# A change to a kernel

A Trainium2 kernel in Tile. Each change is traced through the code before it is run; then its result is given, and at the end why.

## The inputs

From the reference program:

~~~python
D_MODEL = 1024
BATCH = 1
SEQ = 2048
DEPTH = 1
N_MEM = 256
CONV_WIDTH = D_MODEL // 2
CONV_KERNEL = 31
RET_WIDTH = D_MODEL - CONV_WIDTH
RET_HEADS = 4
RET_HEAD_DIM = RET_WIDTH // RET_HEADS
RET_CHUNK = 128
ROPE_BASE = 10000.0
IN_COLS = 2 * CONV_WIDTH + 4 * RET_WIDTH
SPLITS = (CONV_WIDTH, 2 * CONV_WIDTH, 2 * CONV_WIDTH + RET_WIDTH,
          2 * CONV_WIDTH + 2 * RET_WIDTH, 2 * CONV_WIDTH + 3 * RET_WIDTH)
XATTN_HEADS = 4
XATTN_HEAD_DIM = D_MODEL // XATTN_HEADS
D_FF = 4 * D_MODEL
LN_EPS = 1e-5
DN_ALPHA = (2.0 * DEPTH) ** 0.25
DN_BETA = (8.0 * DEPTH) ** -0.25
kernel_name = "deepnorm_conformer_retention_hybrid"
_first_inputs = setup_inputs
_narrow_inputs = setup_inputs
~~~

The reference program's inputs, by name, type and shape:

~~~text
x: float32 [1, 2048, 1024]
mem: float32 [1, 256, 1024]
w_in: float32 [1, 1024, 3072]
conv_w: float32 [1, 31, 512]
conv_b: float32 [1, 512]
conv_ln_g: float32 [1, 512]
conv_ln_b: float32 [1, 512]
ret_gn_g: float32 [1, 512]
ret_gn_b: float32 [1, 512]
w_out: float32 [1, 1024, 1024]
ln1_g: float32 [1, 1024]
ln1_b: float32 [1, 1024]
w_xq: float32 [1, 1024, 1024]
w_xk: float32 [1, 1024, 1024]
w_xv: float32 [1, 1024, 1024]
w_xo: float32 [1, 1024, 1024]
ln2_g: float32 [1, 1024]
ln2_b: float32 [1, 1024]
w_up: float32 [1, 1024, 4096]
w_down: float32 [1, 4096, 1024]
ln3_g: float32 [1, 1024]
ln3_b: float32 [1, 1024]
~~~

## The kernel

This version passes the check below. Parts that the changes do not touch are left out, as marked.

~~~python
import math
from contextlib import ExitStack
import numpy as np
import concourse.bass as bass
import concourse.tile as tile
from concourse import mybir
from concourse.masks import make_identity
from concourse._compat import with_exitstack
F32 = mybir.dt.float32
F32R = mybir.dt.float32r
AF = mybir.ActivationFunctionType
ALU = mybir.AluOpType
PSUM = bass.MemoryType.PSUM
P = 128
D = 1024
S = 2048
KT = D // P
T = 1024
NH = S // T
CW = 512
TAPS = 31
HEADS = 4
HD = 128
NMEM = 256
XH = 4
DFF = 4096
FT = DFF // P
NBLK = FT // 4
EPS = 1e-5
ALPHA = 2.0 ** 0.25
BUFS = {"V": 3, "X": 16, "Ya": 10, "Yb": 6, "Z": 8, "R": 4, "B": 2, "Ha": 2, "Hb": 3, "Hc": 3}
@with_exitstack
def hybrid_layer(ctx: ExitStack, tc: tile.TileContext, a: dict, out: bass.AP):
# ... lines 34 to 36 left out
    def follow(ins, other):
        tc.add_manual_dep(ins.ins, other.ins.name,
                          mybir.DependencyInfo(mybir.DependencyClass.NoSync, mybir.DependencyReason.DATA),
                          reason="order as written")
    class Engine:
        def __init__(self, eng, kind):
            self.eng, self.kind, self.last = eng, kind, None
        def __getattr__(self, name):
            fn = getattr(self.eng, name)
            def op(*args, **kw):
                ins = fn(*args, **kw)
                if ordered[self.kind]:
                    if self.last is not None:
                        follow(ins, self.last)
                    self.last = ins
                return ins
            return op
    pe = Engine(nc.tensor, "pe")
    dve, act, pool = (Engine(e, "rest") for e in (nc.vector, nc.scalar, nc.gpsimd))
    scratch = ctx.enter_context(tc.tile_pool(name="scratch", bufs=1, space=bass.MemoryType.DRAM))
    cu_d = scratch.tile([4, P, S], F32, name="cu_d")
    rt_d = scratch.tile([4, P, S], F32, name="rt_d")
    x1_d = scratch.tile([S, D], F32, name="x1_d")
    x2_d = scratch.tile([S, D], F32, name="x2_d")
    xo_d = [scratch.tile([P, 7, 4, 512], F32, name=f"xo_d{h}") for h in range(NH)]
    h_d = [[scratch.tile([P, 2, 2, 2, 512], F32, name=f"h_d{h}_{b}") for b in range(NBLK)] for h in range(NH)]
    wuo_d = [[scratch.tile([P, 2, 512], F32, name=f"wuo_d{f}_{i}") for i in range(7)] for f in range(FT // 2)]
    wdo_d = [[scratch.tile([P, 2, 512], F32, name=f"wdo_d{f}_{i}") for i in range(7)] for f in range(FT // 2)]
    const = ctx.enter_context(tc.tile_pool(name="const", bufs=1))
    small = ctx.enter_context(tc.tile_pool(name="small", bufs=4))
    slots = ctx.enter_context(tc.tile_pool(name="slots", bufs=1))
    psum = ctx.enter_context(tc.tile_pool(name="psum", bufs=1, space=PSUM))
    def sb(tag, shape, name, dtype=F32):
        return slots.tile(shape, dtype, name=name, tag=tag, bufs=BUFS[tag])
    def pp(name, cols=512):
        return psum.tile([P, cols], F32, name=name, tag="p", bufs=3)
    def pt_(name):
        return psum.tile([P, 512], F32, name=name, tag="t", bufs=1)
    def psm(name, cols=512):
        return psum.tile([P, cols], F32, name=name, tag="s", bufs=2)
    def pw(name):
        return psum.tile([P, 512], F32, name=name, tag="w", bufs=2)
    last_load = [None]
    def load(dst, src):
        i = sp.dma_start(dst, src)
        if last_load[0] is not None:
            follow(i, last_load[0])
        last_load[0] = i
        return i
    ident = const.tile([P, P], F32, name="ident")
    make_identity(nc, ident)
    eps_t = const.tile([P, 1], F32, name="eps_t")
    pool.memset(eps_t, EPS)
    mhalf = const.tile([P, 4], F32, name="mhalf")
    pool.memset(mhalf, -0.5)
    def matmul(ps, lhsT, rhs, start, stop, **kw):
        pe.matmul(ps, lhsT=lhsT, rhs=rhs, start=start, stop=stop, **kw)
    def transpose(dst, src):
        pe.transpose(dst, src, ident)
    def passes(ps, lhi, llo, rhi, rlo, first, last, **kw):
        matmul(ps, lhi, rhi, first, False, **kw)
        matmul(ps, lhi, rlo, False, False, **kw)
        matmul(ps, llo, rhi, False, last, **kw)
    def run(units, hooks):
        hooks = sorted(hooks, key=lambda q: q[0])
        for i, unit in enumerate(units):
            while hooks and hooks[0][0] <= i:
                hooks.pop(0)[1]()
            unit()
        for _, fn in hooks:
            fn()
    def lo_pool(lo, raw, hi):
        shape = raw.shape
        if len(shape) == 2 and shape[1] > 512:
            for o in range(0, shape[1], 512):
                lo_pool(lo[:, o:o + 512], raw[:, o:o + 512], hi[:, o:o + 512])
        elif len(shape) == 3 and shape[1] * shape[2] > 512:
            for o in range(0, shape[1], shape[1] // 2):
                q = slice(o, o + shape[1] // 2)
                pool.tensor_tensor(lo[:, q, :], raw[:, q, :], hi[:, q, :].bitcast(F32), op=ALU.subtract)
        else:
            pool.tensor_tensor(lo, raw, hi.bitcast(F32), op=ALU.subtract)
    def lo_dve(lo, raw, hi):
        dve.tensor_tensor(lo, raw, hi.bitcast(F32), op=ALU.subtract)
    def half_stats(src, st, i):
        if st is None:
            st = small.tile([P, 2, 6], F32, name="st", tag="st")
        dve.bn_stats(st[:, i, :], src[:, i * 512:(i + 1) * 512])
        return st
    def mean_rstd(src, width, st=None):
        n = width // 512
        if st is None:
            for i in range(n):
                st = half_stats(src, st, i)
        mv = small.tile([P, 2], F32, name="mv", tag="mv")
        dve.bn_aggr(mv, st[:, :n, :])
        rs = small.tile([P, 1], F32, name="rs", tag="rs")
        pool.tensor_tensor(rs, mv[:, 1:2], eps_t, op=ALU.add)
        pool.tensor_tensor(rs, rs, mhalf[:, :1], op=ALU.pow)
        return mv, rs
    def norm(z, st=None):
        norm_late(z, st)()
    def norm_late(z, st=None):
        mv, rs = mean_rstd(z, D, st)
        nb = small.tile([P, 1], F32, name="nb", tag="nb")
        pool.tensor_scalar(nb, mv[:, 0:1], rs, -1.0, op0=ALU.mult, op1=ALU.mult)
        return lambda: act.activation(z, z, AF.Identity, scale=rs, bias=nb)
    def affine(z, g, b, dst, cut=512):
        for eng, sl in ((dve, slice(0, cut)), (pool, slice(cut, 1024)))[:1 if cut == D else 2]:
            eng.tensor_tensor(z[:, sl], z[:, sl], g[:, sl], op=ALU.mult)
            eng.tensor_tensor(z[:, sl], z[:, sl], b[:, sl], op=ALU.add)
        return sp.dma_start(dst, z)
    def layer_norm(z, g, b, dst):
        norm(z)
        return affine(z, g, b, dst)
    def layer_norm_last(z, g, b, dst, st):
        mv, rs = mean_rstd(z, D, st)
        nb = small.tile([P, 1], F32, name="nb", tag="nb")
        pool.tensor_scalar(nb, mv[:, 0:1], rs, -1.0, op0=ALU.mult, op1=ALU.mult)
        sl = slice(704, 1024)
        act.activation(z[:, sl], z[:, sl], AF.Identity, scale=rs, bias=nb)
        pool.tensor_tensor(z[:, sl], z[:, sl], g[:, sl], op=ALU.mult)
        pool.tensor_tensor(z[:, sl], z[:, sl], b[:, sl], op=ALU.add)
        for q in (slice(0, 352), slice(352, 704)):
            dve.scalar_tensor_tensor(z[:, q], z[:, q], mv[:, 0:1], g[:, q], op0=ALU.subtract, op1=ALU.mult)
            dve.scalar_tensor_tensor(z[:, q], z[:, q], rs, b[:, q], op0=ALU.mult, op1=ALU.add)
            sp.dma_start(dst[:, q], z[:, q])
        act.dma_start(dst[:, sl], z[:, sl])
    convw = const.tile([P, 4, TAPS], F32, name="convw")
    convb = const.tile([P, 4], F32, name="convb")
    halo = const.tile([P, 4, TAPS - 1], F32, name="halo")
    mask = const.tile([P, P], F32, name="mask")
    vsc = const.tile([P, HEADS], F32, name="vsc")
    epsn = const.tile([P, HEADS], F32, name="epsn")
    gng = const.tile([P, HEADS], F32, name="gng")
    gnb = const.tile([P, HEADS], F32, name="gnb")
    def load_consts():
        load(convw, a["conv_w"])
        load(convb, a["conv_b"])
        load(mask, a["mask"])
        load(vsc, a["vsc"])
        load(epsn, a["epsn"])
        load(gng, a["ret_gn_g"])
        load(gnb, a["ret_gn_b"])
        dve.tensor_scalar(convw, convw, 0.5, None, op0=ALU.mult)
        dve.tensor_scalar(gng, gng, 0.5, None, op0=ALU.mult)
        dve.tensor_scalar(gnb, gnb, 0.5, None, op0=ALU.mult)
    pending = []
    turn = [0]
    def pump(n):
        for _ in range(n):
            if not pending:
                return
            turn[0] += 1
            q = pending[turn[0] % min(2, len(pending))]
            q.pop(0)()
            if not q:
                pending.remove(q)
    def taps(n, units):
        return [((2 * i + 1) * units // (2 * n), lambda: pump(1)) for i in range(n)]
    def queue_conv(h, c, tb, u):
        state = {}
        o = tb * 512
        def first():
            state["acc"] = pw("cacc")
            dve.tensor_scalar(state["acc"], u[:, o:o + 512], convw[:, c, 0:1], convb[:, c:c + 1],
                              op0=ALU.mult, op1=ALU.add)
        def tap(k):
            dve.scalar_tensor_tensor(state["acc"], u[:, o + k:o + k + 512], convw[:, c, k:k + 1],
                                     state["acc"], op0=ALU.mult, op1=ALU.add)
        def last():
            tap(TAPS - 1)
            ev = sb("Z", [P, 512], "cev")
            act.copy(ev, state["acc"])
            t0 = h * T + o
            sp.dma_start(cu_d[c, :, t0:t0 + 512], ev)
# ... lines 213 to 215 left out
    def raw_ahead(upto):
        while fed[0] < min(upto, len(feed)):
            feed[fed[0]].append(feed[fed[0]][0]())
            fed[0] += 1
    def split_next():
        raw_ahead(fed[1] + 4)
        _, split, raw = feed[fed[1]]
        fed[1] += 1
        split(raw)
    def feed_x(h, tb, k):
        def go():
            raw = sb("R", [P, 2, 512], "xraw")
            t0 = h * T + tb * 512
            load(raw, a["xT"][:, k:k + 2, t0:t0 + 512])
            return raw
        def split(raw):
            hi = sb("X", [P, 2, 512], "xhi", F32R)
            lo = sb("X", [P, 2, 512], "xlo", F32R)
            act.copy(hi, raw)
            (lo_pool if h else lo_dve)(lo, raw, hi)
            xall.setdefault((h, tb), []).append((hi, lo))
        feed.append([go, split])
    def feed_w(i, k):
        def go():
            raw = sb("R", [P, 2, 384], "wraw")
            _, c, part = groups[i]
            load(raw, a["w_in"][c + 4 * part][:, k:k + 2, :])
            return raw
        def split(raw):
            hi = sb("Ya" if k < 6 else "Yb", [P, 2, 384], "whi", F32R)
            lo = sb("Ya" if k < 4 else "Yb", [P, 2, 384], "wlo", F32R)
            act.copy(hi, raw)
            lo_pool(lo, raw, hi)
            wq.setdefault(i, []).append((hi, lo))
        feed.append([go, split])
    def feed_out(k):
        def go():
            raw = sb("R", [P, D], "worw")
            load(raw, a["w_out"][k])
            return raw
        def split(raw):
            hi = sb("X", [P, D], "wohi", F32R)
            lo = sb("X", [P, D], "wolo", F32R)
            act.copy(hi, raw)
            (lo_dve if k < 4 and k % 2 else lo_pool)(lo, raw, hi)
            wout[k] = (hi, lo)
        feed.append([go, split])
# ... lines 263 to 265 left out
    def stages():
        cur = later[:]
        later.clear()
        return cur
    def head_tile(h, hd, tt, wg, sg, gn, extra):
# ... lines 271 to 276 left out
        def unit(k):
            xh, xl = xt[k // 2]
            wh, wl = wg[k // 2]
            passes(ps, xh[:, k % 2, tk], xl[:, k % 2, tk], wh[:, k % 2, :], wl[:, k % 2, :], k == 0, k == KT - 1)
# ... lines 281 to 283 left out
        def v4(t):
            return t.rearrange("p (g s d) -> p g s d", g=2, s=2)
        def tab(i):
            return aux[:, i, :].rearrange("p (s d) -> p s d", s=2).unsqueeze(1).broadcast_to([P, 2, 2, 64])
# ... lines 288 to 291 left out
        qkb = sb("Hb", [P, 512], "qkb")
# ... lines 293 to 297 left out
        if j == 0:
            gn["yr"] = sb("B", [P, 2, 512], "yr")
            gn["bst"] = small.tile([P, 4, 6], F32, name="bst", tag="bst")
            gn["mv"] = small.tile([P, 4, 2], F32, name="mv4", tag="mv4")
        yr, bst, mv4 = gn["yr"], gn["bst"], gn["mv"]
        ysb = yr[:, 0, :]
        def s1():
            pt = pt_("pt")
            transpose(pt[:, 0:P], qk[:, 0:P])
            transpose(pt[:, P:2 * P], qk[:, P:2 * P])
            act.copy(qkT, pt[:, 0:256])
            psW = psm("psW", P)
            matmul(psW, qk[:, P:2 * P], vt, True, True)
            if gi == 0:
                act.copy(new, psW)
            else:
                dve.scalar_tensor_tensor(new, old, cd[hd], psW, op0=ALU.mult, op1=ALU.add)
        def s2():
            psS = psm("psS", P)
            matmul(psS, qkT[:, P:2 * P], qkT[:, 0:P], True, True)
            dve.scalar_tensor_tensor(sT, psS, 1.0 / cd[hd], mask, op0=ALU.mult, op1=ALU.mult)
            later.append((2, s3))
        def s3():
# ... lines 321 to 329 left out
            rs4 = small.tile([P, 4], F32, name="rs4", tag="rs4")
# ... lines 331 to 334 left out
        def s4():
            rs4 = gn["rs"]
            for i in range(4):
                y = ysb[:, i * P:(i + 1) * P]
                dve.tensor_scalar(y, y, mv4[:, i, 0:1], rs4[:, i:i + 1], op0=ALU.subtract, op1=ALU.mult)
            later.append((6, s5))
        def s5():
            pyt = pt_("pyt")
            for i in range(4):
                transpose(pyt[:, i * P:(i + 1) * P], ysb[:, i * P:(i + 1) * P])
            r = yr[:, 1, :]
            act.activation(r, pyt, AF.Identity, scale=gng[:, hd:hd + 1], bias=gnb[:, hd:hd + 1])
            tb = tt // 4
            pool.tensor_tensor(r, r, sg[:, tb * 512:(tb + 1) * 512], op=ALU.mult)
            t0 = h * T + tb * 512
            sp.dma_start(rt_d[hd, :, t0:t0 + 512], r)
        later.append((4, s1))
        later.append((8, s2))
    NT = S // P
    wout = {}
    def bcast(tag, names, width):
        t = sb(tag, [P, len(names), width], "bc_" + names[0])
        for i, n in enumerate(names):
            load(t[:, i, :], a[n].partition_broadcast(P))
        return [t[:, i, :] for i in range(len(names))]
    order = [4, 5, 6, 7, 0, 1, 2, 3]
    blk = {}
    ready = {}
    clgb = []
    def load_b(tt):
        if tt % 2 == 0:
            t0 = tt * P
            for nm, src in (("c", cu_d), ("r", rt_d)):
                blk[nm, tt] = blk[nm, tt + 1] = sb("Ya", [P, 4, 256], nm + "blk")
                load(blk[nm, tt], src[:, :, t0:t0 + 256].rearrange("c p t -> p c t"))
        xr = sb("Z", [P, D], "xr")
        load(xr, a["x"][tt * P:(tt + 1) * P, :])
        ready[tt] = [xr]
    def prep_b(tt, bank):
        cblk = blk.pop(("c", tt))
        tk = slice((tt % 2) * P, (tt % 2 + 1) * P)
        pt = bank("bt")
        for c in range(4):
            transpose(pt[:, c * P:(c + 1) * P], cblk[:, c, tk])
        ready[tt] += [pt, *mean_rstd(pt, CW)]
    def prep_b1(tt):
        xr, pt, mv, rs = ready[tt]
        rblk = blk.pop(("r", tt))
        clg, clb = clgb
        tk = slice((tt % 2) * P, (tt % 2 + 1) * P)
        hhi = sb("Yb", [P, KT, P], "hhi", F32R)
        hlo = sb("Yb", [P, KT, P], "hlo", F32R)
        z = sb("Ha", [P, CW], "z")
        dve.scalar_tensor_tensor(z, pt, mv[:, 0:1], clg, op0=ALU.subtract, op1=ALU.mult)
        dve.scalar_tensor_tensor(z, z, rs, clb, op0=ALU.mult, op1=ALU.add)
        th = sb("Hb", [P, CW], "thb")
        act.activation(th, z, AF.Tanh, scale=0.5)
        act.copy(hhi[:, 4:8, :], rblk[:, :, tk])
        lo_pool(hlo[:, 4:8, :], rblk[:, :, tk], hhi[:, 4:8, :])
        def silu():
            dve.scalar_tensor_tensor(z, th, 1.0, z, op0=ALU.add, op1=ALU.mult)
        ready[tt] = [xr, hhi, hlo, z, silu]
    def prep_b2(tt):
        xr, hhi, hlo, z, _ = ready[tt]
        pb = psm("bt2")
        for c in range(4):
            transpose(pb[:, c * P:(c + 1) * P], z[:, c * P:(c + 1) * P])
        h2 = hhi[:, 0:4, :].rearrange("p c t -> p (c t)")
        l2 = hlo[:, 0:4, :].rearrange("p c t -> p (c t)")
        act.mul(h2, pb, 0.5)
        dve.scalar_tensor_tensor(l2, pb, 0.5, h2.bitcast(F32), op0=ALU.mult, op1=ALU.subtract)
    def out_b(tt, hooks):
        xr, hhi, hlo = ready.pop(tt)[:3]
        ps = [pp("po") for _ in range(2)]
        def unit(n, i):
            sl = slice(n * 512, (n + 1) * 512)
            k = order[i]
            whi, wlo = wout[k]
            passes(ps[n], hhi[:, k, :], hlo[:, k, :], whi[:, sl], wlo[:, sl], i == 0, i == KT - 1)
            if i == KT - 1:
                dve.scalar_tensor_tensor(xr[:, sl], xr[:, sl], ALPHA, ps[n], op0=ALU.mult, op1=ALU.add)
        if tt == 0:
            seq = [(n, i) for q in range(2) for n in range(2) for i in range(4 * q, 4 * q + 4)]
        else:
            seq = [(n, i) for n in range(2) for i in range(KT)]
        run([lambda q=q: unit(*q) for q in seq], hooks)
        layer_norm(xr, l1g, l1b, x1_d[tt * P:(tt + 1) * P, :])
    def load_cln():
        clgb.extend(bcast("Ya", ["conv_ln_g", "conv_ln_b"], CW))
        load_b(0)
    def tail_hooks(tt):
        hooks = {1: [(1, load_cln)], 5: [(1, lambda: prep_b(0, pp)), (7, lambda: prep_b1(0))],
                 6: [(3, lambda: ready[0][4]()), (5, lambda: load_b(1))], 7: [(1, lambda: prep_b2(0))]}
        return hooks.get(tt, [])
    mem = []
    def load_mem():
        for k in range(0, KT, 4):
            raw = sb("R", [P, 4, NMEM], "mraw")
            load(raw, a["memT"][:, k:k + 4, :])
            hi = sb("Ya", [P, 4, NMEM], "mhi", F32R)
            lo = sb("Ya", [P, 4, NMEM], "mlo", F32R)
            act.copy(hi, raw)
            lo_pool(lo, raw, hi)
            mem.append((hi, lo))
    def load_c(w, i, dve_lo, tag="Yb"):
        raw = sb("R", [P, D], "craw")
        load(raw, a[w][i])
        hi = sb(tag, [P, D], "chi", F32R)
        lo = sb(tag, [P, D], "clo", F32R)
        act.copy(hi, raw)
        (lo_dve if dve_lo else lo_pool)(lo, raw, hi)
        return hi, lo
    KP = range(0, KT, 2)
    groups = [(h, c, part) for h in range(NH) for c in range(4) for part in range(2)]
    wq = {}
    xall = {}
# ... lines 451 to 458 left out
    for k in order:
        feed_out(k)
    for _ in range(2 * len(KP)):
        split_next()
    load_consts()
    ordered["pe"] = ordered["rest"] = True
    for gi, (h, c, part) in enumerate(groups):
        wg = wq.pop(gi)
        if part == 0:
            u = sb("Z", [P, TAPS - 1 + T], "u")
            if h == 0:
                pool.memset(u[:, :TAPS - 1], 0.0)
            else:
                pool.tensor_copy(u[:, :TAPS - 1], halo[:, c, :])
            sg = sb("Z", [P, T], "sg")
            for tb in range(2):
                ps = [pp("pj") for _ in range(3)]
                th = sb("Z", [P, 2, 512], "th")
                o = TAPS - 1 + tb * 512
                def proj(j, k):
                    wh, wl = wg[k // 2]
                    xh, xl = xall[h, tb][k // 2]
                    w = slice(j * P, (j + 1) * P)
                    passes(ps[j], wh[:, k % 2, w], wl[:, k % 2, w], xh[:, k % 2, :], xl[:, k % 2, :],
                           k == 0, k == KT - 1)
                if gi == 0 and tb == 0:
                    seq = [(j, k) for k in range(KT) for j in (1, 0, 2)]
                else:
                    seq = [(j, k) for j in (1, 0, 2) for k in range(KT)]
                def gate_u():
                    act.activation(th[:, 0, :], ps[1], AF.Tanh, scale=0.5)
                    dve.scalar_tensor_tensor(u[:, o:o + 512], th[:, 0, :], 1.0, ps[0], op0=ALU.add, op1=ALU.mult)
                at = 24 if gi == 0 and tb == 0 else 16
                hooks = stages() + taps(14 if tb == 0 else 15, 24) + [(at, gate_u)]
                hooks += [(6 * i + 3, split_next) for i in range(4 if c == 0 else 2)]
                run([lambda q=q: proj(*q) for q in seq], hooks)
                act.activation(th[:, 1, :], ps[2], AF.Tanh, scale=0.5)
                pump(2)
                dve.scalar_tensor_tensor(sg[:, tb * 512:(tb + 1) * 512], th[:, 1, :], 1.0, ps[2],
                                        op0=ALU.add, op1=ALU.mult)
                queue_conv(h, c, tb, u)
            if h + 1 < NH:
                pool.tensor_copy(halo[:, c, :], u[:, T:T + TAPS - 1])
        else:
            gn = {}
            for tt in range(T // P):
                last = h == NH - 1 and c == 3
                hooks = tail_hooks(tt) if last else []
                if (tt < 4 and not last) or (tt >= 4 and c == 3):
                    hooks.append((2, split_next))
                head_tile(h, c, tt, wg, sg, gn, hooks)
    ordered["rest"] = False
    cw = []
    for tt in range(NT):
        hooks = stages()
        if tt + 2 < NT:
            load_b(tt + 2)
        if tt == 0:
            for k in range(4):
                split_next()
            hooks = [(n - n // 3, fn) for n, fn in hooks]
            hooks += [(n, lambda: [fn() for _, fn in stages()]) for n in (9, 12, 15)]
            l1g, l1b = [bcast("B", [n], D)[0] for n in ("ln1_g", "ln1_b")]
            hooks += [(1, lambda: prep_b(1, pp)), (4, lambda: prep_b1(1)), (5, lambda: ready[1][4]())]
        if tt + 2 < NT:
            at = 2 if tt else 11
            hooks += [(at, lambda tt=tt: prep_b(tt + 2, pt_)), (at + 3, lambda tt=tt: prep_b1(tt + 2)),
                      (at + 4, lambda tt=tt: ready[tt + 2][4]())]
        if tt + 1 < NT:
            hooks.append((9, lambda tt=tt: prep_b2(tt + 1)))
        out_b(tt, hooks)
        pump(12)
        if tt == 6:
            pump(4 * TAPS)
        if tt == NT - 4:
            load_mem()
            cw.append(load_c("w_xk", 0, False))
        if tt == NT - 2:
            cw.append(load_c("w_xk", 1, True, "Ya"))
            cw.append(load_c("w_xk", 2, False, "Ya"))
    ordered["pe"] = False
    kvT = {}
    for nm, w in (("k", "w_xk"), ("v", "w_xv")):
        tl = []
        for ct in range(KT):
            if nm == "k" and ct < len(cw):
                hi, lo = cw[ct]
            else:
# ... lines 547 to 550 left out
            for k in range(KT):
                mh, ml = mem[k // 4]
                c = slice(k * P, (k + 1) * P)
                passes(ps[:, :NMEM], hi[:, c], lo[:, c], mh[:, k % 4, :], ml[:, k % 4, :], k == 0, k == KT - 1)
            th, tlo = tl[-1][0][:, ct % 4, :], tl[-1][1][:, ct % 4, :]
            act.copy(th, ps[:, :NMEM])
            lo_dve(tlo, ps[:, :NMEM], th)
        kvT[nm] = tl
    qk_t = {}
    for hd in range(XH):
        wt = [load_c("w_xq", 2 * hd + i, i) for i in range(2)]
        n, o = hd // 2, slice((hd % 2) * NMEM, (hd % 2 + 1) * NMEM)
        for fp in range(KT // 2):
            if hd % 2 == 0:
                qk_t[fp, n] = (sb("X", [P, 2, 512], "qkh", F32R), sb("X", [P, 2, 512], "qkl", F32R))
            ps = pp("pc").rearrange("p (f m) -> p f m", f=2)
            for f in range(2):
                fs = slice((2 * fp + f) * P, (2 * fp + f + 1) * P)
                for i in range(2):
                    k = 2 * hd + i
# ... lines 571 to 574 left out
            act.copy(qh[:, :, o], ps)
            lo_dve(ql[:, :, o], ps, qh[:, :, o])
    vo = []
    def vo_tile(name):
        i = 2 * len(vo) + (name == "vol")
        return sb("Ya" if i < 10 else "Yb", [P, D], name, F32R)
    vh = [[("Ha", "Ha"), ("Hb", "Hc")], [("Hb", "Hb"), ("Hc", "Hc")]]
    for hd in range(XH):
        raws = []
        for i in range(2):
            raw = sb("R", [P, D], "oraw")
# ... lines 586 to 592 left out
        for n in range(2):
            sl = slice(n * 512, (n + 1) * 512)
            wt = []
            for i in range(2):
# ... lines 597 to 599 left out
                act.copy(hi, raws[i][:, sl])
                (lo_dve if i else lo_pool)(lo, raws[i][:, sl], hi)
                wt.append((hi, lo))
            for mt in range(2):
                ps = pp("pc")
                for i in range(2):
                    k = 2 * hd + i
                    th, tl = kvT["v"][k // 4]
                    ms = slice(mt * P, (mt + 1) * P)
                    passes(ps, th[:, k % 4, ms], tl[:, k % 4, ms], wt[i][0], wt[i][1], i == 0, i == 1)
                act.copy(outs[mt][0][:, sl], ps)
                lo_dve(outs[mt][1][:, sl], ps, outs[mt][0][:, sl])
    stage = {}
    probs = {}
    def d_load(tt):
        xr = sb("Z", [P, D], "xd")
        load(xr, x1_d[tt * P:(tt + 1) * P, :])
        stage[tt] = xr
    def d_in(tt, g):
        if g == 0:
            hi = sb("R", [P, KT, P], "dhi", F32R)
            lo = sb("R", [P, KT, P], "dlo", F32R)
# ... lines 622 to 628 left out
        act.copy(hs, pt)
        lo_dve(lo[:, g * 4:(g + 1) * 4, :].rearrange("p c t -> p (c t)"), pt, hs)
    def d_score(tt, n, ps, hooks):
        xr, hi, lo = stage[tt]
        def unit(k):
            qh, ql = qk_t[k // 2, n]
            passes(ps, hi[:, k, :], lo[:, k, :], qh[:, k % 2, :], ql[:, k % 2, :], k == 0, k == KT - 1)
        run([lambda k=k: unit(k) for k in range(KT)], hooks)
    def d_soft(tt, n, ps, pr, mx, sm):
        h2 = slice(2 * n, 2 * n + 2)
        dve.tensor_reduce(mx[:, h2], ps.rearrange("p (h m) -> p h m", h=2), op=ALU.max,
                          axis=mybir.AxisListType.X)
        dve.tensor_scalar(mx[:, h2], mx[:, h2], -1.0 / 16.0, None, op0=ALU.mult)
        for i in range(2):
            hd = 2 * n + i
            ms = slice(hd * NMEM, (hd + 1) * NMEM)
            act.activation(pr[:, ms], ps[:, i * NMEM:(i + 1) * NMEM], AF.Exp, scale=1.0 / 16.0,
                           bias=mx[:, hd:hd + 1], accum_out=sm[:, hd:hd + 1])
        dve.reciprocal(sm[:, h2], sm[:, h2])
        for i in range(2):
            hd = 2 * n + i
            ms = slice(hd * NMEM, (hd + 1) * NMEM)
            dve.tensor_scalar(pr[:, ms], pr[:, ms], sm[:, hd:hd + 1], None, op0=ALU.mult)
    ph = [[("Ha", "Ha"), ("Hb", "Hb")], [("Hb", "Hc"), ("Hc", "Hc")]]
    def d_probs(tt, g):
        pr, parts = probs[tt]
        pt = (psm if g else pt_)("dp")
        for c in range(4):
            o = (g * 4 + c) * P
            transpose(pt[:, c * P:(c + 1) * P], pr[:, o:o + P])
        ta, tb_ = ph[tt % 2][g]
        hi = sb(ta, [P, 512], "phi", F32R)
        lo = sb(tb_, [P, 512], "plo", F32R)
        act.copy(hi, pt)
        lo_dve(lo, pt, hi)
        parts.append((hi, lo))
    def d_out(tt, hooks=()):
        xr = stage.pop(tt)[0]
        parts = probs.pop(tt)[1]
        ps = [pp("po") for _ in range(2)]
        def unit(n, k):
            sl = slice(n * 512, (n + 1) * 512)
            hi, lo = parts[k // 4]
            c = slice((k % 4) * P, (k % 4 + 1) * P)
            passes(ps[n], hi[:, c], lo[:, c], vo[k][0][:, sl], vo[k][1][:, sl], k == 0, k == KT - 1)
            if k == KT - 1:
                dve.scalar_tensor_tensor(xr[:, sl], xr[:, sl], ALPHA, ps[n], op0=ALU.mult, op1=ALU.add)
        run([lambda q=(n, k): unit(*q) for n in range(2) for k in range(KT)], list(hooks))
        normed[tt] = xr
        return layer_norm(xr, l2g, l2b, x2_d[tt * P:(tt + 1) * P, :])
    normed = {}
    pair = {}
    def x2_turn(tt, g):
        xr = normed[tt]
        pt = (pt_ if g else psm)("xt")
        for c in range(4):
            o = (g * 4 + c) * P
            transpose(pt[:, c * P:(c + 1) * P], xr[:, o:o + P])
        if g:
            normed.pop(tt)
        h, j = tt // 8, tt % 8 // 2
        half = [slice(0, 512), slice(512, 1024)]
        def keep(i, t):
            sp.dma_start(xo_d[h][:, i - 1, :, j * P:(j + 1) * P], t.rearrange("p (k t) -> p k t", k=4))
        if g == 0:
            pair[tt % 2] = sb("V", [P, D], "xv")
        x0 = pair[0]
        if tt % 2 == 0:
            act.copy(x0[:, half[g]], pt)
            keep((1, 2)[g], x0[:, half[g]])
            return
        x1 = pair[1]
        if g == 0:
            ts = pair[2] = sb("V", [P, D], "xs")
            act.copy(x1[:, half[0]], pt)
            dve.tensor_tensor(ts[:, half[0]], pt, x0[:, half[0]], op=ALU.subtract)
            keep(5, ts[:, half[0]])
        else:
            ts = pair[2]
            act.copy(x1[:, half[1]], pt)
            keep(3, x1[:, half[1]])
            dve.tensor_tensor(ts[:, half[1]], pt, ts[:, half[0]], op=ALU.subtract)
            dve.tensor_tensor(x1[:, half[0]], pt, x1[:, half[0]], op=ALU.subtract)
            keep(6, ts[:, half[1]])
            keep(7, x1[:, half[0]])
            pool.tensor_tensor(x0[:, half[1]], x0[:, half[1]], ts[:, half[1]], op=ALU.subtract)
            keep(4, x0[:, half[1]])
    first_load = [True]
    def eload(dst, src):
        i = load(dst, src)
        if first_load[0]:
            follow(i, stores[NT - 4])
            first_load[0] = False
    TURN = [1, 2, 6, 7, 5, 3, 4]
    XTAG = {1: "X", 2: "X", 6: "X", 7: "X", 5: "Ya", 3: "Ya", 4: "Yb"}
    xo = {}
    def x_operand(h, i):
        parts = []
        for k in (0, 2):
            raw = sb("R", [P, 2, 512], "er")
            eload(raw, xo_d[h][:, i - 1, k:k + 2, :])
            hi = sb(XTAG[i], [P, 2, 512], "ehi", F32R)
            lo = sb(XTAG[i], [P, 2, 512], "elo", F32R)
            act.copy(hi, raw)
            (lo_dve if k else lo_pool)(lo, raw, hi)
            parts.append((hi, lo))
        xo[h, i] = parts
    def split(z, src, lo):
        act.copy(z[:, 0, :], src)
        lo(z[:, 1, :], src, z[:, 0, :])
    def keep_split(dst, z):
        sp.dma_start(dst, z.bitcast(F32))
    def left_sums(a11, a12, a21, a22, s1, s2, s4, eng):
        eng.tensor_tensor(s1, a21, a22, op=ALU.add)
        eng.tensor_tensor(s2, s1, a11, op=ALU.subtract)
        eng.tensor_tensor(a21, a11, a21, op=ALU.subtract)
        eng.tensor_tensor(s4, a12, s2, op=ALU.subtract)
        return {1: a11, 2: a12, 3: s4, 4: a22, 5: s1, 6: s2, 7: a21}
    wup = {}
    def up_weights(h, f):
        if h:
            def go(i):
                z = sb("Z", [P, 2, 512], "uo", F32R)
                eload(z.bitcast(F32), wuo_d[f][i - 1])
                wup[f, i] = z
            for i in TURN:
                go(i)
            return
        a0, a1 = sb("R", [P, D], "ur0"), sb("R", [P, D], "ur1")
        eload(a0, a["w_up"][2 * f])
        eload(a1, a["w_up"][2 * f + 1])
        sa, sc = sb("V", [P, D], "us"), sb("V", [P, 512], "us4")
        c0, c1 = slice(0, 512), slice(512, 1024)
        ops = left_sums(a0[:, c0], a0[:, c1], a1[:, c0], a1[:, c1], sa[:, c0], sa[:, c1], sc, pool)
        for i in TURN:
            z = sb("Z", [P, 2, 512], "uo", F32R)
            split(z, ops[i], lo_pool)
            keep_split(wuo_d[f][i - 1], z)
            wup[f, i] = z
    class Chain:
        pass
    def up_product(ps, c, i, start):
        w = wup.pop((c.f, i))
        x = xo[c.h, i]
        for k in range(4):
            hi, lo = x[k // 2]
            sl = slice(k * P, (k + 1) * P)
            passes(ps, w[:, 0, sl], w[:, 1, sl], hi[:, k % 2, :], lo[:, k % 2, :], start and k == 0, k == 3,
                   skip_group_check=True)
    def h_tile(c, f, tb):
        return sb("Hc" if f == tb else "Ha", [P, 512], "hs"), h_d[c.h][c.f // 2][:, c.f % 2, f, tb, :]
    def squared(c, f, tb, ps, snap):
        t, dst = h_tile(c, f, tb)
        if snap is None:
            act.activation(t, ps, AF.Relu)
            dve.scalar_tensor_tensor(t, ps, 0.0, t, op0=ALU.max, op1=ALU.mult)
        else:
            dve.tensor_tensor(t, ps, snap, op=ALU.add)
            dve.scalar_tensor_tensor(t, t, 0.0, t, op0=ALU.max, op1=ALU.mult)
        sp.dma_start(dst, t)
    def snapshot(ps):
        t = sb("Hb", [P, 512], "sn")
        act.copy(t, ps)
        return t
    def up_rest3(c):
        up_product(c.a, c, 3, False)
        squared(c, 0, 1, c.a, None)
    def up_rest4(c):
        up_product(c.c, c, 4, False)
        squared(c, 1, 0, c.c, c.s2)
    def up_phase(h):
        last = None
        for f in range(FT // 2):
            c = Chain()
            c.h, c.f = h, f
            up_weights(h, f)
            c.a = pp("ua")
            up_product(c.a, c, 1, True)
            s1 = snapshot(c.a)
            if last:
                up_rest3(last)
            b = pw("ub")
            up_product(b, c, 2, True)
            squared(c, 0, 0, b, s1)
            if last:
                up_rest4(last)
            up_product(c.a, c, 6, False)
            c.s2 = snapshot(c.a)
            c.c = psm("uc")
            up_product(c.c, c, 7, True)
            up_product(c.a, c, 5, False)
            s3 = snapshot(c.a)
            squared(c, 1, 1, c.c, s3)
            last = c
            if f == FT // 2 - 1 and h + 1 < NH:
                for i in TURN:
                    x_operand(h + 1, i)
        up_rest3(last)
        up_rest4(last)
    DTURN = [1, 2, 6, 7, 5, 4, 3]
    wdn = {}
    wn = [0]
    def down_weights(h, blk):
        fps = (2 * blk, 2 * blk + 1)
        ops = {}
        if h == 0:
            sc = sb("V", [P, D], "ds4")
            for n, f in enumerate(fps):
                b0, b1 = sb("R", [P, D], "dr0"), sb("R", [P, D], "dr1")
                eload(b0, a["w_down"][2 * f])
                eload(b1, a["w_down"][2 * f + 1])
                c0, c1 = slice(0, 512), slice(512, 1024)
                sa = sb("V", [P, D], "ds")
                t4 = sc[:, (c0, c1)[n]]
                pool.tensor_tensor(sa[:, c0], b0[:, c1], b0[:, c0], op=ALU.subtract)
                pool.tensor_tensor(sa[:, c1], b1[:, c1], sa[:, c0], op=ALU.subtract)
                pool.tensor_tensor(b0[:, c1], b1[:, c1], b0[:, c1], op=ALU.subtract)
                pool.tensor_tensor(t4, b1[:, c0], sa[:, c1], op=ALU.subtract)
                ops[f] = {1: b0[:, c0], 2: b1[:, c0], 3: b1[:, c1], 4: t4, 5: sa[:, c0], 6: sa[:, c1], 7: b0[:, c1]}
        for i in DTURN:
            for f in fps:
                z = sb("X" if wn[0] % 22 < 16 else "Yb", [P, 2, 512], "do", F32R)
                wn[0] += 1
                if h == 0:
                    split(z, ops[f][i], lo_dve if i in (3, 6) else lo_pool)
                    keep_split(wdo_d[f][i - 1], z)
                else:
                    eload(z.bitcast(F32), wdo_d[f][i - 1])
                wdn[f, i] = z
    def hidden(h, blk, g):
        raw = {}
        for n, (f, tb) in enumerate(((0, 0), (0, 1), (1, 1), (1, 0))):
            raw[f, tb] = sb(("Hb", "Hb", "Hb", "Ha")[n], [P, 2, 256], "hr")
            eload(raw[f, tb], h_d[h][blk][:, :, f, tb, g * 256:(g + 1) * 256])
        s1, s2, s4 = (sb("Hc", [P, 2, 256], n) for n in ("hs1", "hs2", "hs4"))
        ops = left_sums(raw[0, 0], raw[1, 0], raw[0, 1], raw[1, 1], s1, s2, s4, dve)
        out = {}
        for i in DTURN:
            z = sb("Ya", [P, 2, 2, 256], "ho", F32R)
            act.copy(z[:, 0], ops[i])
            (lo_dve if i in (2, 4) and h == 0 else lo_pool)(z[:, 1], ops[i], z[:, 0])
            out[i] = z
        return out
    acc = {}
    fresh = set()
    def load_acc(h):
        for tt in range(8):
            z = sb("Z", [P, D], "acc")
            eload(z, x2_d[h * T + tt * P:h * T + (tt + 1) * P, :])
            acc[h, tt] = z
            fresh.update({(h, tt, 0), (h, tt, 1)})
    def add_to(h, tt, n, ps):
        z = acc[h, tt][:, n * 512:(n + 1) * 512]
        if (h, tt, n) in fresh:
            fresh.discard((h, tt, n))
            dve.scalar_tensor_tensor(z, z, ALPHA, ps, op0=ALU.mult, op1=ALU.add)
        else:
            dve.tensor_tensor(z, z, ps, op=ALU.add)
    def down_group(h, blk, g, hop, qs, done):
        def product(ps, i, q, start):
            cols = slice(q * P, (q + 1) * P)
            z = hop[i]
            for n in range(2):
                w = wdn[2 * blk + n, i]
                passes(ps, z[:, 0, n, cols], z[:, 1, n, cols], w[:, 0, :], w[:, 1, :], start and n == 0, n == 1,
                       skip_group_check=True)
        banks = {}
        for i in DTURN:
            for q in qs:
                t0 = 4 * g + 2 * q
                if i == 1:
                    banks["a", q] = pp("da")
                elif i == 2:
                    banks["b", q] = pw("db")
                elif i == 7:
                    banks["c", q] = psm("dc")
                ps = banks["b" if i == 2 else "c" if i in (7, 4) else "a", q]
                product(ps, i, q, i in (1, 2, 7))
                tt, n = {1: (t0, 0), 2: (t0, 0), 6: (t0 + 1, 0), 7: (t0 + 1, 1), 5: (t0 + 1, 1), 4: (t0 + 1, 0),
                         3: (t0, 1)}[i]
                add_to(h, tt, n, ps)
                if done and i in (3, 4):
                    done(tt)
    def down_phase(h):
        load_acc(h)
        def done(tt):
            z = acc[h, tt]
            t0 = h * T + tt * P
            if h == NH - 1 and tt == 6:
                layer_norm_last(z, l3g, l3b, out[t0:t0 + P, :], half_stats(z, half_stats(z, None, 0), 1))
            else:
                layer_norm(z, l3g, l3b, out[t0:t0 + P, :])
        for blk in range(NBLK):
            down_weights(h, blk)
            for g in range(2):
                hop = hidden(h, blk, g)
                end = blk == NBLK - 1
                if end and h == NH - 1 and g == 1:
                    for q in range(2):
                        down_group(h, blk, g, hop, (q,), done)
                else:
                    down_group(h, blk, g, hop, (0, 1), done if end else None)
    for tt in range(3):
        d_load(tt)
    for tt in range(2):
        for g in range(2):
            d_in(tt, g)
    l2g, l2b = [bcast("B", [n], D)[0] for n in ("ln2_g", "ln2_b")]
    stores = {}
    ordered["pe"] = True
    for tt in range(NT + 1):
        ph0 = [(3, lambda: d_probs(tt - 1, 0)), (5, lambda: d_probs(tt - 1, 1))] if tt else []
        out_hooks = []
        if tt < NT:
            pr = sb("Z", [P, D], "pr")
            sm = small.tile([P, XH], F32, name="sm", tag="sm")
            mx = small.tile([P, XH], F32, name="mx", tag="mx")
            ps = pw("psc")
            d_score(tt, 0, ps, ph0)
            d_soft(tt, 0, ps, pr, mx, sm)
            ps = pw("psc")
            hooks = []
            if tt + 3 < NT:
                d_load(tt + 3)
            if tt + 2 < NT:
                hooks = [(3, lambda: d_in(tt + 2, 0)), (5, lambda: d_in(tt + 2, 1))]
            d_score(tt, 1, ps, hooks)
            d_soft(tt, 1, ps, pr, mx, sm)
            probs[tt] = (pr, [])
            if tt == NT - 1:
                for i in TURN[:4]:
                    x_operand(0, i)
                out_hooks = [(11, lambda: d_probs(tt, 0)), (13, lambda: d_probs(tt, 1))]
        if tt >= 2:
            out_hooks += [(4, lambda: x2_turn(tt - 2, 0)), (7, lambda: x2_turn(tt - 2, 1))]
        if tt >= 1:
            stores[tt - 1] = d_out(tt - 1, out_hooks)
    for i in TURN[4:]:
        x_operand(0, i)
    for g in range(2):
        x2_turn(NT - 1, g)
    up_phase(0)
    l3g, l3b = [bcast("B", [n], D)[0] for n in ("ln3_g", "ln3_b")]
    up_phase(1)
    for h in range(NH):
        down_phase(h)
def _constants():
    f32 = np.float32
    half = HD // 2
    inv = np.power(f32(10000.0), -np.linspace(0.0, 1.0, half, dtype=f32)).astype(f32)
    ang = (np.arange(S, dtype=f32)[:, None] * inv[None, :]).astype(f32)
    c, s = np.cos(ang).astype(f32), np.sin(ang).astype(f32)
    rope = np.stack([np.concatenate([c, c], 1), np.concatenate([-s, s], 1)], 1)
    rope = np.ascontiguousarray(rope.reshape(S // P, P, 2, HD))
    i = np.arange(P, dtype=np.float64)
    mask = (i[None, :] >= i[:, None]).astype(f32)
    lg = np.log1p(-2.0 ** (-5.0 - np.arange(HEADS, dtype=np.float64)))
    vsc = np.exp(-lg[None, :] * (i[:, None] + 1.0)).astype(f32)
    cn = np.exp(lg[None, :] * (i[:, None] + 1.0 + P)) * HD ** -0.5
    epsn = (EPS / (cn * cn)).astype(f32)
    return {"rope": rope, "mask": mask, "vsc": vsc, "epsn": epsn}
_ORDER = ["x", "xT", "memT", "w_in", "conv_w", "conv_b", "conv_ln_g", "conv_ln_b", "ret_gn_g", "ret_gn_b",
          "w_out", "ln1_g", "ln1_b", "w_xq", "w_xk", "w_xv", "w_xo", "ln2_g", "ln2_b", "w_up", "w_down",
          "ln3_g", "ln3_b", "rope", "mask", "vsc", "epsn"]
def kernel(**inputs):
    import concourse.bacc as _bacc
    from concourse.bass_utils import run_bass_kernel_spmd as _run
    v = {n: np.asarray(t) for n, t in inputs.items()}
    def tiles(w, cols):
        return w.reshape(KT, P, -1, cols).transpose(2, 1, 0, 3)
    w_in = v["w_in"][0].reshape(KT, P, 6, 4, P)
    groups = [w_in[:, :, [0, 1, 5], c] for c in range(4)] + [w_in[:, :, [2, 3, 4], c] for c in range(4)]
    lay = {
# ... lines 1002 to 1013 left out
        "w_xo": v["w_xo"][0].reshape(KT, P, D),
        "w_up": tiles(v["w_up"][0], P).reshape(FT, P, D),
        "w_down": v["w_down"][0].reshape(FT, P, D),
    }
    for n in ("conv_ln_g", "conv_ln_b", "ln1_g", "ln1_b", "ln2_g", "ln2_b", "ln3_g", "ln3_b"):
# ... lines 1019 to 1022 left out
    for n in _ORDER:
        arr = np.ascontiguousarray(lay[n])
        arrays[f"in_{n}_dram"] = arr
        aps[n] = nc.dram_tensor(f"in_{n}_dram", arr.shape, mybir.dt.from_np(arr.dtype), kind="ExternalInput").ap()
    out = nc.dram_tensor("out_0_dram", (S, D), F32, kind="ExternalOutput").ap()
# ... lines 1028 to 1032 left out
~~~

## The check

Each version is built for the chip and then run in the instruction-level simulator with its race detector on. The run must end, and the outputs must be finite and agree with the reference within bounds. A version can fail by a data race, a semaphore race, a deadlock, NaN or inf, wrong values, a read of memory that it has not written, or a refusal by the build. The simulator fills memory that was never written with NaN and refuses most reads of bytes that still belong to an earlier tile. Tile gives a tile its slot at its first write; tiles of one tag take their slots in the order in which the code first writes them, while other ready work may be reordered; a deadlock over slots is found when the kernel is built.

## Change 1, to the kernel above

~~~diff
--- before.py
+++ after.py
@@ -691,7 +691,7 @@
         def keep(i, t):
             sp.dma_start(xo_d[h][:, i - 1, :, j * P:(j + 1) * P], t.rearrange("p (k t) -> p k t", k=4))
         if g == 0:
-            pair[tt % 2] = sb("V", [P, D], "xv")
+            pair[tt % 2] = sb("V" if tt < NT - 2 else "Ya", [P, D], "xv")
         x0 = pair[0]
         if tt % 2 == 0:
             act.copy(x0[:, half[g]], pt)
@@ -699,7 +699,7 @@
             return
         x1 = pair[1]
         if g == 0:
-            ts = pair[2] = sb("V", [P, D], "xs")
+            ts = pair[2] = sb("V" if tt < NT - 2 else "Yb", [P, D], "xs")
             act.copy(x1[:, half[0]], pt)
             dve.tensor_tensor(ts[:, half[0]], pt, x0[:, half[0]], op=ALU.subtract)
             keep(5, ts[:, half[0]])
@@ -796,61 +796,75 @@
     def up_rest4(c):
         up_product(c.c, c, 4, False)
         squared(c, 1, 0, c.c, c.s2)
-    def up_phase(h):
+    def up_phase(h, extra, nxt):
         last = None
+        final = FT // 2 - 1
+        if h == 0:
+            up_weights(h, 0)
         for f in range(FT // 2):
             c = Chain()
             c.h, c.f = h, f
-            up_weights(h, f)
+            if f < final:
+                up_weights(h, f + 1)
+            elif h + 1 < NH:
+                up_weights(h + 1, 0)
+            end = nxt if f == final else lambda i: None
             c.a = pp("ua")
             up_product(c.a, c, 1, True)
+            end(1)
             s1 = snapshot(c.a)
             if last:
                 up_rest3(last)
+            for fn in extra.get(f, ()):
+                fn()
             b = pw("ub")
             up_product(b, c, 2, True)
+            end(2)
             squared(c, 0, 0, b, s1)
             if last:
                 up_rest4(last)
             up_product(c.a, c, 6, False)
+            end(6)
             c.s2 = snapshot(c.a)
             c.c = psm("uc")
             up_product(c.c, c, 7, True)
+            end(7)
             up_product(c.a, c, 5, False)
+            end(5)
             s3 = snapshot(c.a)
             squared(c, 1, 1, c.c, s3)
             last = c
-            if f == FT // 2 - 1 and h + 1 < NH:
-                for i in TURN:
-                    x_operand(h + 1, i)
         up_rest3(last)
+        nxt(3)
         up_rest4(last)
+        nxt(4)
     DTURN = [1, 2, 6, 7, 5, 4, 3]
     wdn = {}
     wn = [0]
-    def down_weights(h, blk):
-        fps = (2 * blk, 2 * blk + 1)
-        ops = {}
-        if h == 0:
-            sc = sb("V", [P, D], "ds4")
-            for n, f in enumerate(fps):
-                b0, b1 = sb("R", [P, D], "dr0"), sb("R", [P, D], "dr1")
-                eload(b0, a["w_down"][2 * f])
-                eload(b1, a["w_down"][2 * f + 1])
-                c0, c1 = slice(0, 512), slice(512, 1024)
-                sa = sb("V", [P, D], "ds")
-                t4 = sc[:, (c0, c1)[n]]
-                pool.tensor_tensor(sa[:, c0], b0[:, c1], b0[:, c0], op=ALU.subtract)
-                pool.tensor_tensor(sa[:, c1], b1[:, c1], sa[:, c0], op=ALU.subtract)
-                pool.tensor_tensor(b0[:, c1], b1[:, c1], b0[:, c1], op=ALU.subtract)
-                pool.tensor_tensor(t4, b1[:, c0], sa[:, c1], op=ALU.subtract)
-                ops[f] = {1: b0[:, c0], 2: b1[:, c0], 3: b1[:, c1], 4: t4, 5: sa[:, c0], 6: sa[:, c1], 7: b0[:, c1]}
-        for i in DTURN:
-            for f in fps:
+    sums = {}
+    def down_sums(blk):
+        sc = sb("V", [P, D], "ds4")
+        for n, f in enumerate((2 * blk, 2 * blk + 1)):
+            b0, b1 = sb("R", [P, D], "dr0"), sb("R", [P, D], "dr1")
+            eload(b0, a["w_down"][2 * f])
+            eload(b1, a["w_down"][2 * f + 1])
+            c0, c1 = slice(0, 512), slice(512, 1024)
+            sa = sb("V", [P, D], "ds")
+            t4 = sc[:, (c0, c1)[n]]
+            pool.tensor_tensor(sa[:, c0], b0[:, c1], b0[:, c0], op=ALU.subtract)
+            pool.tensor_tensor(sa[:, c1], b1[:, c1], sa[:, c0], op=ALU.subtract)
+            pool.tensor_tensor(b0[:, c1], b1[:, c1], b0[:, c1], op=ALU.subtract)
+            pool.tensor_tensor(t4, b1[:, c0], sa[:, c1], op=ALU.subtract)
+            sums[f] = {1: b0[:, c0], 2: b1[:, c0], 3: b1[:, c1], 4: t4, 5: sa[:, c0], 6: sa[:, c1], 7: b0[:, c1]}
+    def down_weights(h, blk, turn):
+        if h == 0 and turn[0] == 1:
+            down_sums(blk)
+        for i in turn:
+            for f in (2 * blk, 2 * blk + 1):
                 z = sb("X" if wn[0] % 22 < 16 else "Yb", [P, 2, 512], "do", F32R)
                 wn[0] += 1
                 if h == 0:
-                    split(z, ops[f][i], lo_dve if i in (3, 6) else lo_pool)
+                    split(z, sums[f][i], lo_dve if i in (3, 6) else lo_pool)
                     keep_split(wdo_d[f][i - 1], z)
                 else:
                     eload(z.bitcast(F32), wdo_d[f][i - 1])
@@ -871,8 +885,8 @@
         return out
     acc = {}
     fresh = set()
-    def load_acc(h):
-        for tt in range(8):
+    def load_acc(h, g):
+        for tt in range(4 * g, 4 * g + 4):
             z = sb("Z", [P, D], "acc")
             eload(z, x2_d[h * T + tt * P:h * T + (tt + 1) * P, :])
             acc[h, tt] = z
@@ -909,25 +923,32 @@
                 add_to(h, tt, n, ps)
                 if done and i in (3, 4):
                     done(tt)
-    def down_phase(h):
-        load_acc(h)
-        def done(tt):
-            z = acc[h, tt]
-            t0 = h * T + tt * P
-            if h == NH - 1 and tt == 6:
-                layer_norm_last(z, l3g, l3b, out[t0:t0 + P, :], half_stats(z, half_stats(z, None, 0), 1))
+    def done(h, tt):
+        z = acc[h, tt]
+        t0 = h * T + tt * P
+        if h == NH - 1 and tt == 6:
+            layer_norm_last(z, l3g, l3b, out[t0:t0 + P, :], half_stats(z, half_stats(z, None, 0), 1))
+        else:
+            layer_norm(z, l3g, l3b, out[t0:t0 + P, :])
+    steps = [(h, blk, g) for h in range(NH) for blk in range(NBLK) for g in range(2)]
+    hops = {}
+    def down_all():
+        for k, (h, blk, g) in enumerate(steps):
+            if blk == 0:
+                load_acc(h, g)
+            if k + 1 < len(steps):
+                hops[k + 1] = hidden(*steps[k + 1])
+            if blk + 1 < NBLK:
+                down_weights(h, blk + 1, DTURN[4:] if g else DTURN[:4])
+            elif h + 1 < NH:
+                down_weights(h + 1, 0, DTURN[4:] if g else DTURN[:4])
+            end = (lambda tt: done(h, tt)) if blk == NBLK - 1 else None
+            hop = hops.pop(k)
+            if k == len(steps) - 1:
+                for q in range(2):
+                    down_group(h, blk, g, hop, (q,), end)
             else:
-                layer_norm(z, l3g, l3b, out[t0:t0 + P, :])
-        for blk in range(NBLK):
-            down_weights(h, blk)
-            for g in range(2):
-                hop = hidden(h, blk, g)
-                end = blk == NBLK - 1
-                if end and h == NH - 1 and g == 1:
-                    for q in range(2):
-                        down_group(h, blk, g, hop, (q,), done)
-                else:
-                    down_group(h, blk, g, hop, (0, 1), done if end else None)
+                down_group(h, blk, g, hop, (0, 1), end)
     for tt in range(3):
         d_load(tt)
     for tt in range(2):
@@ -959,19 +980,24 @@
                 for i in TURN[:4]:
                     x_operand(0, i)
                 out_hooks = [(11, lambda: d_probs(tt, 0)), (13, lambda: d_probs(tt, 1))]
-        if tt >= 2:
+        if 2 <= tt < NT:
             out_hooks += [(4, lambda: x2_turn(tt - 2, 0)), (7, lambda: x2_turn(tt - 2, 1))]
         if tt >= 1:
             stores[tt - 1] = d_out(tt - 1, out_hooks)
     for i in TURN[4:]:
         x_operand(0, i)
-    for g in range(2):
-        x2_turn(NT - 1, g)
-    up_phase(0)
+    up_phase(0, {0: [lambda: x2_turn(NT - 2, 0), lambda: x2_turn(NT - 2, 1)],
+                 1: [lambda: x2_turn(NT - 1, 0), lambda: x2_turn(NT - 1, 1)]}, lambda i: x_operand(1, i))
     l3g, l3b = [bcast("B", [n], D)[0] for n in ("ln3_g", "ln3_b")]
-    up_phase(1)
-    for h in range(NH):
-        down_phase(h)
+    def first_down(i):
+        if i in DTURN[:5]:
+            down_weights(0, 0, [i])
+        if i == 3:
+            hops[0] = hidden(*steps[0])
+        if i == 4:
+            down_weights(0, 0, DTURN[5:])
+    up_phase(1, {}, first_down)
+    down_all()
 def _constants():
     f32 = np.float32
     half = HD // 2
~~~

### Trace

1. Hunks in order.
- `x2_turn`: for tt = 14, 15 `xv` moves from tag V to Ya; `xs` at tt = 15 moves to Yb.
- `up_phase`: `up_weights` is called one trip ahead (tags Z with 8 slots, R, V); callbacks `end(i)`/`nxt(i)` follow each product; `extra` hooks run before `pw("ub")`.
- `down_weights` takes a `turn` list; the sums go to `down_sums` (R 4, V 3); the `do` tiles keep X/Yb by `wn % 22`.
- `load_acc(h, g)` loads four Z tiles per group.
- `down_all`: `hidden` one step ahead (Ya 10, Hb, Ha, Hc), weights one block ahead.
- Main: the last two `x2_turn` pairs move into `up_phase(0)`; `first_down` is the callback of `up_phase(1)`.

2. Order on TensorE. `ordered["pe"] = True` is set before the attention loop and never cleared, so every matmul and transpose follows the one written before it. `ordered["rest"]` is False. All `eload` calls are chained by `load` through `follow(i, last_load[0])`. A slot is freed only after the last reader of its tile.

3. Tag Ya at the end of the attention loop. Left are the five `vo` pairs under `i < 10`, which are released after `d_out(15)`. Then `x_operand(0, i)` for `TURN[4:]` = 5, 3, 4 runs. `XTAG[5]` and `XTAG[3]` are Ya, each with 2 parts × (hi, lo) = 4 tiles, so 8 Ya slots are taken; operand 4 takes 4 of the 6 Yb slots. These stay until the last trip of `up_phase(0)`. The new `xv` tiles for tt = 14 and 15 take Ya slots 9 and 10, and `xs` takes Yb slot 5. The counts are 10 of 10 and 5 of 6, which fit. The shape `[P, D]` in fp32 is 4 KiB per partition, the size already used in both tags by `vo_tile`.

4. Tag Z with weights one trip ahead. Entering `up_phase(0)`, `normed[14]` and `normed[15]` are `xd` tiles of tag Z, now read only by the transposes of `x2_turn` inside trips f = 0 and f = 1. Does the ring of 8 hold? Write order of the Z tiles: `up_weights(0, 0)` gives 7 `uo` tiles in `TURN` order 1, 2, 6, 7, 5, 3, 4, then at f = 0 `up_weights(0, 1)` gives 7 more.
- Held: xd14, xd15, so 6 slots are free once `pr` of tt = 15 is released by `d_probs`.
- (0,1), (0,2), (0,6), (0,7), (0,5), (0,3) take the six.
- PE order in trip 0: product (0,1), transposes of tt = 14, products (0,2), (0,6), (0,7), (0,5). All have their weights. This frees 5 `uo` slots and xd14, whose store to `x2_d` depends on no slot.
- These six go to (0,4), (1,1), (1,2), (1,6), (1,7), (1,5).
- Trip 1: (1,1), rest3 with (0,3), transposes of tt = 15, (1,2), rest4 with (0,4), and so on. Each weight is written before it is needed, because consumption lags allocation order only for i = 3 and 4, which hold at most 2 slots plus xd15.
The ring does not lock on Z alone.

5. R and V in that phase. `up_weights(0, f)` takes 2 R and 2 V tiles, released after the splits, which need only Z slots. With V at 3 slots, `us` of f+1 gets a slot and `us4` waits for a V of trip f, freed by the splits of trip f. `xv` of tt ≥ 14 no longer takes V. The PSUM tiles in `x2_turn`: g = 0 takes `psm` (2 slots); in trip 1 `last.c` holds one until rest4 and the other is free. This closes.

6. End of `up_phase(0)`, f = 15. `up_weights(1, 0)` is written first: seven `eload` into Z, in the load chain, before the loads of `x_operand(1, i)`. Z at that point: (14,3) and (14,4) are consumed during trip 15, (15,·) are seven. The loads (h1, f0, 1..) take slots as they free. The seventh load, (h1,0,4), needs a slot: trip 15 must have freed enough that at most 7 others are live. The six earlier new tiles plus (15,3) and (15,4) make 8, so it waits for product (15,3), rest3. That product reads `xo[0, 3]`, already resident, and needs none of the later loads. The `x_operand(1, i)` loads wait behind it in the chain, which costs time only. `xo[c.h, i]` is keyed by h, so nothing is overwritten. `xo_d[1]` is completed by `x2_turn(15, ·)` in trip 1, written earlier. The snapshots and `squared` need Hb, Ha, Hc only. No cycle forms here.

7. `first_down` at f = 15 of `up_phase(1)`. `end(1)` calls `down_weights(0, 0, [1])`, where `turn[0] == 1` runs `down_sums(0)`: 4 R, 3 V, all free. Each call for 1, 2, 6 and 7 writes 2 X tiles after an X operand of 4 tiles is freed. `DTURN[:5]` = 1, 2, 6, 7, 5 gives wn 0 to 9. `hidden(0, 0, 0)` comes at `nxt(3)`, with `h_d[0][0]` long written; Ya operands 5 and 3 are released by then. `nxt(4)` gives wn 10 to 13. The `hr` tiles use Hb ×3: `last.s2` holds one Hb until `up_rest4`, whose PE product needs nothing from `hidden`. The `squared` of rest4 allocates an Ha tile after `hr` number 4 (Ha, 2 slots): rest3's `hs` (f=0, tb=1) is Ha and frees on its store, so rest4 gets a slot and releases s2. This resolves.

8. `down_all`, weight ring. Block 0 holds X ×14 until step g = 1. Step k = 0 writes block 1's `DTURN[:4]`: 8 tiles, wn 14, 15 in X and 16 to 21 in Yb, exactly filling 16 and 6. Step 1 writes wn 22 to 27 in X; these wait for step 1's products, which free (1), (2), (6) pairs. Step 2 writes wn 28 to 35 in X: block 0 is all released, X holds 14, 15, 22 to 27, so 8 are free. Step 3 writes wn 36, 37 in X, needing 14, 15 (i = 1 of block 1, freed by step 3's first products), and 38 to 41 in Yb, freed likewise. R and V: `down_sums(blk+2)` needs the 4 R and 3 V of the previous sums, freed by the splits of step g = 1, which depend only on that step's products. 22 slots cover 14 + 8.

9. Ya with `hidden` ahead. `hops[k]` holds 7; `hidden(k+1)` takes 3 at once and the rest as step k's products free `ho` tiles in `DTURN` order. Its raw Hb, Ha, Hc tiles wait meanwhile; step k needs none of them.

10. Load chain at the change of half. Step k = 15 (h0, blk 7, g1) loads weights for h1 with `eload` into slots freed by step 15's products. Step 14 loads wn tiles that fit as in step 8. `wdo_d` of block 0 was written long before. `load_acc(1, 0)` at k = 16 needs four Z slots, freed after `done` in step 14; `load_acc(1, 1)` waits on step 15. The waits of `load_acc` point backwards. At k = 0, `load_acc(0, 0)` takes Z freed by the up weights. `fresh` and `acc` keys for group g are 4g to 4g+3, matching `t0 = 4 * g + 2 * q`.

11. The lines that allocate `kvT`, `outs` and part of `d_in` are left out. Engine queue orders chosen by the scheduler for ACT, DVE and Pool are also not fixed by the printed lines.

12. Weighing. No read precedes its write, and every slot count fits, several with zero margin. The riskiest new access is the write of the wn 14 to 21 tiles while block 0 is live, closed by `"X" if wn[0] % 22 < 16 else "Yb"`, which gives exactly 22 slots for 14 + 8. A slot deadlock at build is the remaining risk; the forecast is a pass.

Verdict before the run: it passes the check (chance of passing: 62 in 100).

### Result

The version deadlocked.

~~~text
DeadlockException: Deadlock detected!
Tile hr_16563 (needed by I-16564, InstDMACopy from kernel.py::81) is waiting for a slot of tag 'Hb' of pool 'slots' (bufs=3); all of that tag's slots are held by hr_16559, hr_16561, sn_16494.
If the tiles on a line above must be live at the same time, raise bufs= for their tag or give some of them another tag.
  line 1054, in kernel: with tile.TileContext(nc) as tc:
~~~

## Trying a fix

The message has a third `hr` tile waiting for Hb, whose three slots hold two `hr` tiles and the snapshot `sn_16494`. In `up_phase(1)`, `nxt(3)` runs after `up_rest3(last)` and before `up_rest4(last)`, and the changed `first_down` calls `hidden` there. The fitting snapshot is `c.s2` of trip 15, last read by the `squared` of `up_rest4`. That `squared` first writes an Ha tile, later in the code than the fourth `hr`, also Ha. The fourth load follows the third in the `load` chain, so third `hr`, snapshot, `hs`, fourth `hr` form a cycle. Step 7 counted two Ha slots but missed tag order. The repair must write `up_rest4`'s tile first: call `hidden` at `nxt(4)`. The `hidden` calls in `down_all` come after all snapshots.

~~~diff
--- before.py
+++ after.py
@@ -993,7 +993,6 @@
         if i in DTURN[:5]:
             down_weights(0, 0, [i])
-        if i == 3:
+        if i == 4:
             hops[0] = hidden(*steps[0])
-        if i == 4:
             down_weights(0, 0, DTURN[5:])
     up_phase(1, {}, first_down)
~~~

With the call at `nxt(4)`, the Ha order is rest3's `hs`, rest4's `hs`, then the fourth `hr`; rest4 needs no load of `hidden`, so the snapshot goes and Hb opens. Ya has ten slots for seven `ho` tiles once operands 5 and 3 are released. The remaining risk is a fault in `down_all` that this one hid: its weight ring fills exactly 22 slots, and `hidden` ahead has three spare Ya slots. Recounted, both waits point to earlier products. Chance of passing: 85 in 100.

The patched version passed the check.

The run confirms that writing `hidden` after `up_rest4` ends the deadlock, and that no fault in `down_all` was hidden behind it, in the simulator, not on a chip. It does not single out `c.s2`, a reading of the code. The patch cures the fault and keeps the early `hidden`, giving up only its place ahead of `up_rest4`. Moving `nxt(3)` behind `up_rest4(last)` is another place, not run. Two sentences of the try need correcting. Step 7 did not miss the tag order, which it states; it missed the load chain that holds the fourth `hr` behind the third. Nor must the repair write `up_rest4`'s tile first: the message also offers more `bufs=` or another tag, neither of which was run.

## Why change 1 failed

Two rules decide the case. Tiles of one tag are first written in code order, as the check states, and `follow(i, last_load[0])` keeps each `load` behind the one before. The first two `hr` tiles cannot leave early, since `left_sums` begins with `a21 + a22` and `a22` is the third. Before the change, `hidden` ran only in `down_phase`, after both calls of `up_phase`.

On a chip. The build stops while the instructions are being ordered, so no program exists and nothing reaches a chip.

The trace in hindsight. Step 7 reached the place and closed it wrongly. It noted that `squared` of rest4 "allocates an Ha tile after `hr` number 4", then concluded "so rest4 gets a slot and releases s2. This resolves."

It checked that an Ha slot would be free, and assumed that the fourth `hr` could be written. Step 2 had already recorded that all `eload` calls are chained; joined to step 7, that gives the fault from printed lines alone. "Needs nothing from `hidden`" held for the matmuls, not for the DVE add that frees the snapshot.

Step 12's "every slot count fits" is false for Hb at that point: `s2` cannot leave before the fourth `hr` is written, so three `hr` tiles plus `s2` make 4 for 3 slots. The weight ring it named as riskiest recounts correctly (14 + 8 = 22) and stands unchanged in the patched version, which passed.

To carry over. When a prefetch is moved ahead of the code that frees a slot it needs, follow the freeing instruction's own output tile as well: if that tile comes, in its tag's order, after a tile of the prefetch whose load is chained behind the load that waits for the slot, the waits close a cycle even with a slot free in that tag.
